# A change to a kernel

A Trainium2 kernel in Tile. Each change is traced through the code before it is run; then its result is given, and at the end why.

## The inputs

From the reference program:

~~~python
D_MODEL = 1024
BATCH = 1
SEQ = 1024
DEPTH = 1
HEAD_DIM = 64
ATTN_Q_HEADS = D_MODEL // (2 * HEAD_DIM)
ATTN_KV_HEADS = ATTN_Q_HEADS // 4
ATTN_GROUP = ATTN_Q_HEADS // ATTN_KV_HEADS
ATTN_WIDTH = ATTN_Q_HEADS * HEAD_DIM
KV_WIDTH = ATTN_KV_HEADS * HEAD_DIM
WINDOW = 128
BLOCK = 128
ROPE_THETA = 500000.0
ROT_DIM = HEAD_DIM // 4
RWKV_HEADS = D_MODEL // (2 * HEAD_DIM)
RWKV_WIDTH = RWKV_HEADS * HEAD_DIM
DECAY_RANK = 64
ICLR_RANK = 64
GATE_RANK = 128
N_BRANCH = 2
D_FF = 4 * D_MODEL
PLE_DIM = 256
NORM_EPS = 1e-6
GN_EPS = 64e-5
O_Q = 0
O_K = O_Q + ATTN_WIDTH
O_V = O_K + KV_WIDTH
O_RWKV = O_V + KV_WIDTH
RWKV_COLS = 3 * RWKV_WIDTH + DECAY_RANK + ICLR_RANK + GATE_RANK
O_GATE = O_RWKV + RWKV_COLS
IN_COLS = O_GATE + N_BRANCH * D_MODEL
kernel_name = 'hybrid_swa_rwkv7_encoder'
_drawn_inputs = setup_inputs
def setup_inputs(seed: int = 0) -> dict:
    key = jax.random.key(seed)
    ks = jax.random.split(key, 32)
    f32 = jnp.float32
    L = DEPTH
    def nrm(k, shape, scale):
        return jax.random.normal(k, shape, f32) * scale
    def gain(k, shape):
        return 1.0 + 0.05 * jax.random.normal(k, shape, f32)
    return {
        'x': nrm(ks[0], (BATCH, SEQ, D_MODEL), 1.0),
        'p': nrm(ks[1], (DEPTH, BATCH, SEQ, PLE_DIM), 1.0),
        'norm_mix': gain(ks[2], (L, D_MODEL)),
        'w_in': nrm(ks[3], (L, D_MODEL, IN_COLS), D_MODEL ** -0.5),
        'shift_mu': jax.random.uniform(ks[4], (L, RWKV_COLS), f32),
        'q_norm': gain(ks[5], (L, HEAD_DIM)),
        'k_norm': gain(ks[6], (L, HEAD_DIM)),
        'sink': nrm(ks[7], (L, ATTN_Q_HEADS), 0.5),
        'w0': jax.random.uniform(ks[8], (L, 2, RWKV_WIDTH), f32, minval=-6.0, maxval=1.0),
        'w2': nrm(ks[9], (L, 2, DECAY_RANK, RWKV_WIDTH), 0.1),
        'a0': nrm(ks[10], (L, 2, RWKV_WIDTH), 0.5),
        'a2': nrm(ks[11], (L, 2, ICLR_RANK, RWKV_WIDTH), ICLR_RANK ** -0.5),
        'g2': nrm(ks[12], (L, GATE_RANK, RWKV_WIDTH), GATE_RANK ** -0.5),
        'k_k': 0.85 + 0.05 * jax.random.normal(ks[13], (L, RWKV_WIDTH), f32),
        'k_a': gain(ks[14], (L, RWKV_WIDTH)),
        'r_k': nrm(ks[15], (L, 2, RWKV_HEADS, HEAD_DIM), 0.1),
        'lnx_w': gain(ks[16], (L, RWKV_WIDTH)),
        'lnx_b': nrm(ks[17], (L, RWKV_WIDTH), 0.02),
        'w_up_attn': nrm(ks[18], (L, ATTN_WIDTH, D_MODEL), ATTN_WIDTH ** -0.5),
        'w_up_rwkv': nrm(ks[19], (L, RWKV_WIDTH, D_MODEL), RWKV_WIDTH ** -0.5),
        'w_out': nrm(ks[20], (L, D_MODEL, D_MODEL), D_MODEL ** -0.5),
        'norm_ffn': gain(ks[21], (L, D_MODEL)),
        'w_ff1': nrm(ks[22], (L, D_MODEL, D_FF), D_MODEL ** -0.5),
        'w_ff2': nrm(ks[23], (L, D_FF, D_MODEL), D_FF ** -0.5),
        'norm_ple': gain(ks[24], (L, D_MODEL)),
        'w_ple_gate': nrm(ks[25], (L, D_MODEL, D_MODEL), D_MODEL ** -0.5),
        'w_ple': nrm(ks[26], (L, PLE_DIM, D_MODEL), PLE_DIM ** -0.5),
    }
def setup_inputs(seed=0):
    import zlib
    import numpy as np
    out = dict(_drawn_inputs(seed))
    spreads = {}
    factors = {'q_norm': 8.0,
     'k_norm': 8.0,
     'sink': 8.0,
     'w2': 4.656,
     'k_k': 3.871,
     'k_a': 3.558,
     'lnx_w': 3.877,
     'lnx_b': 8.0,
     'norm_ple': 26.988}
    for name, (base, spread) in spreads.items():
        noise = np.random.default_rng([zlib.crc32(name.encode()), seed]).standard_normal(out[name].shape)
        drawn = base * np.exp(spread * noise) if base else spread * noise
        out[name] = __import__('jax').numpy.asarray(drawn.astype(out[name].dtype))
    for name, factor in factors.items():
        out[name] = (out[name] * factor).astype(out[name].dtype)
    return out
~~~

## The kernel

This version passes the check below. Parts that the changes do not touch are left out, as marked.

~~~python
from contextlib import ExitStack
import numpy as np
import concourse.bass as bass
import concourse.tile as tile
from concourse import mybir
from concourse._compat import with_exitstack
F32 = mybir.dt.float32
F32R = mybir.dt.float32r
AF = mybir.ActivationFunctionType
ALU = mybir.AluOpType
AX = mybir.AxisListType
PSUM = bass.MemoryType.PSUM
DRAM = bass.MemoryType.DRAM
P = 128
T = 1024
DM = 1024
NT = T // P
KT = DM // P
C = 64
NCH = T // C
NP = 4
NH = 8
ND = 2
# ... lines 24 to 42 left out
NAT = (0, 1)
WQP = (0, 2, 4)
WQPIN = 8
N1AT = 5
# ... lines 47 to 54 stand in the diff
_n = 0
for _name, _w in (("mu", 14), ("w0", 8), ("a0", 8), ("k_k", 4), ("k_a", 4), ("r_k", 8), ("lnx_w", 4), ("lnx_b", 4)):
    PC[_name] = _n
    _n += _w
NPC = _n
def shape_constants():
    i = np.arange(P)
    one = np.zeros((P, P), np.float32)
    one[(i[:, None] // 64) == (i[None, :] // 64)] = 1.0
    gm = np.zeros((P, ND, P), np.float32)
# ... lines 65 to 72 left out
    inv = np.power(np.float32(500000.0), -np.arange(8, dtype=np.float32) * np.float32(2.0) / np.float32(16))
# ... lines 74 to 109 left out
def block_kernel(ctx: ExitStack, tc: tile.TileContext, I: dict, out: bass.AP):
    nc = tc.nc
    def pool(stack, name, bufs=1, **kw):
        return stack.enter_context(tc.tile_pool(name=name, bufs=bufs, reuse_waits="tile", **kw))
    G = pool(ctx, "glob")
    DR = pool(ctx, "dram", space=DRAM)
    def const(name, shape):
        t_ = G.tile(shape, F32, name=name)
        nc.sync.dma_start(t_, I[name])
        return t_
    ra_d = DR.tile([ND, NCH, P, NP, P], F32, name="ra_d")
    bk_d = DR.tile([ND, NCH, P, NP, P], F32, name="bk_d")
    v_d = DR.tile([T, NH * 64], F32, name="v_d")
    sg_d = DR.tile([P, T], F32, name="sg_d")
    bv_d = DR.tile([NP, P, T], F32, name="bv_d")
    at_d = DR.tile([P, NP, T], F32, name="at_d")
    g_d = DR.tile([2 * KT, P, T], F32, name="g_d")
    mg_d = DR.tile([KT, P, T], F32, name="mg_d")
    x1_d = DR.tile([T, DM], F32, name="x1_d")
    hid_d = {r: DR.tile([FF // P // 2, P, 512], F32, name="hid_" + r) for r in ("A11", "A12", "A22", "S1", "S2", "S3", "S4")}
# ... lines 130 to 135 stand in the diff
        ms = pl.tile([P, width], F32, name="ms", tag="rs_ms")
        nc.vector.tensor_scalar(out=ms, in0=ss, scalar1=1.0 / n, scalar2=eps, op0=ALU.mult, op1=ALU.add)
        r = pl.tile([P, width], F32, name="rstd", tag="rs_r")
        nc.gpsimd.tensor_tensor(out=r, in0=ms, in1=neghalf.broadcast_to([P, width]), op=ALU.pow)
        return r
    def after(ins, prev):
        tc.add_manual_dep(
            ins.ins, prev.ins.name,
            mybir.DependencyInfo(mybir.DependencyClass.NoSync, mybir.DependencyReason.DATA),
            reason="keep_in_program_order")
    def split(hi, lo, src, lo_eng=None, pin=False):
        a = nc.scalar.copy(hi, src)
        b = (lo_eng or nc.vector).tensor_tensor(out=lo, in0=src, in1=hi.bitcast(F32), op=ALU.subtract)
        if pin:
            tc.keep_in_program_order(a)
            tc.keep_in_program_order(b)
    def load_w(pl, tag, src, n, bufs=2, sbufs=2, lo_eng=None, stag=None, parts=1, stages=()):
        k = src.shape[1]
        hi = pl.tile([P, k, n], F32R, name="whi", tag=tag + "_hi", bufs=bufs)
        lo = pl.tile([P, k, n], F32R, name="wlo", tag=tag + "_lo", bufs=bufs)
        step = k // parts
        for i in range(0, k, step):
            spl, stg, sb = stages[(i // step) % len(stages)] if stages else (pl, stag or tag + "_st", sbufs)
            st = spl.tile([P, step, n], F32, name="wst", tag=stg, bufs=sb)
# ... lines 160 to 173 stand in the diff
        n = len(pairs)
        for i, (ah, al, bh, bl) in enumerate(pairs):
            nc.tensor.matmul(ps, ah, bh, start=(i == 0), stop=False)
            nc.tensor.matmul(ps, ah, bl, start=False, stop=False)
            nc.tensor.matmul(ps, al, bh, start=False, stop=(i == n - 1))
    def norm_tile(pl, xt, gain, t, parts=1, pin=False, tag="nt_xs", **kw):
        xs = pl.tile([P, DM], F32, name="xs", tag=tag, **kw)
        ss = pl.tile([P, 1], F32, name="ss", tag="nt_ss")
# ... lines 182 to 191 left out
    def transpose_steps(pp, tag, xs, hi_of, lo_of, nk=KT, bufs=2, pin=False):
        for q in range(0, nk, 4):
            w = min(4, nk - q)
            tp = pp.tile([P, 4, P], F32, name="tp", tag=tag, bufs=bufs)
# ... lines 196 to 200 left out
        for _ in transpose_steps(*a, **kw):
# ... lines 202 to 206 left out
    Hh, Hl = [None, None], [None, None]
    for i, ph in ((1, PH1), (0, PH0)):
        Hh[i] = ph.tile([P, KT, 512], F32R, name=f"hh{i}")
        Hl[i] = ph.tile([P, KT, 512], F32R, name=f"hl{i}")
    w_in = I["w_in"].rearrange("(k p) n -> p k n", p=P)
    def proj_steps(c0):
        hi, lo = load_w(PW, "w", w_in[:, :, c0:c0 + P], P, parts=2)
        for h in range(2):
            ps = PMM.tile([P, 512], F32, name="mm", tag="mm", bufs=2)
            mm3(ps, [(hi[:, k, :], lo[:, k, :], Hh[h][:, k, :], Hl[h][:, k, :]) for k in range(KT)])
# ... lines 217 to 228 stand in the diff
            yield
    QW = pool(sQ, "wqkv")
    PMM = pool(sMM, "psA", space=PSUM, side="right")
    with ExitStack() as s0:
# ... lines 233 to 239 left out
        def load_wq(k, eng):
            st = QW.tile([P, 768], F32, name="wqs", bufs=3) if k not in (3, 4) else QW.tile([P, 768], F32, name="wqs", tag="qkv", bufs=2)
            eng.dma_start(st, w_in[:, k, 0:768])
            hi = QW.tile([P, 768], F32R, name=f"wqh{k}")
            lo = QW.tile([P, 768], F32R, name=f"wql{k}")
# ... lines 245 to 247 left out
        ident = const("ident", [P, P])
# ... lines 249 to 278 left out
        parts = []
        def heads(t):
            q2, k4 = parts[t]
            for q in range(3):
                tp = PT0.tile([P, 4, P], F32, name="qtp", tag="tp0", bufs=2)
                for j in range(4):
                    src = q2[:, 4 * q + j, :, :] if q < 2 else k4[:, j // 2, j % 2, :, :]
# ... lines 286 to 318 left out
        for t in range(NT):
# ... lines 320 to 322 left out
            if t == NT - 1:
                sA.close()
                PW = pool(sW, "wA", side="right")
# ... lines 326 to 330 left out
            pss = [PT0.tile([P, 384], F32, name="psq", bufs=4) for _ in range(2)]
# ... lines 332 to 362 left out
            ps = PMM.tile([P, 512], F32, name="mm", tag="mm", bufs=2)
# ... lines 364 to 372 left out
        for _ in h6:
# ... lines 374 to 382 left out
        for _ in h7:
# ... lines 384 to 387 left out
    gmask = const("gmask", [P, ND, P])
# ... lines 389 to 391 left out
    one64_r = G.tile([P, P], F32R, name="one64_r")
    Dt = G.tile([P, ND, NP, NCH], F32, name="Dt")
    def col(name, j):
        return pc[:, PC[name] + j:PC[name] + j + 1]
    with ExitStack() as s1:
        A1 = pool(s1, "prep")
        PX = pool(s1, "psx", space=PSUM)
        one = A1.tile([P, P], F32, name="one", tag="kk", bufs=1)
# ... lines 400 to 427 left out
        def shifted(c0, mi, pss=None, pin=False):
# ... lines 429 to 438 left out
            sm = A1.tile([P, T], F32, name="sm", bufs=1)
# ... lines 440 to 465 left out
        def sums2(w, src):
# ... lines 467 to 476 left out
            pss = []
# ... lines 478 to 483 left out
        def add_bonus(p, rk, vz):
# ... lines 485 to 488 left out
            for q in range(2):
                tp = PX.tile([P, 4, P], F32, name="vtp", tag="px", bufs=6)
# ... lines 491 to 504 left out
        def proj_with(c0, hooks):
            hi, lo = load_w(PW, "w", w_in[:, :, c0:c0 + P], P, parts=2)
            pss, i = [], 0
            for h in range(2):
                ps = PMM.tile([P, 512], F32, name="mm", tag="mm", bufs=2)
# ... lines 510 to 516 left out
        for p in range(NP):
# ... lines 518 to 537 left out
            for d in range(ND):
# ... lines 539 to 543 left out
                Lc = th.rearrange("p (c t) -> p c t", t=C)
# ... lines 545 to 558 left out
                def ch(x):
# ... lines 560 to 574 left out
                else:
                    nc.vector.scalar_tensor_tensor(out=rk, in0=kd, scalar=col("r_k", NP + p), in1=rk, op0=ALU.mult, op1=ALU.add)
                    nc.vector.tensor_tensor(out=rk, in0=rk, in1=rz, op=ALU.mult)
                nc.sync.dma_start(ra_d[d, :, :, p, :].rearrange("c q x -> q c x"), ra.rearrange("q c a t -> q c (a t)"))
                nc.sync.dma_start(bk_d[d, :, :, p, :].rearrange("c q x -> q c x"), bk.rearrange("q c a t -> q c (a t)"))
            bonus = add_bonus(p, rk, vz)
# ... lines 581 to 589 stand in the diff
        nc.sync.dma_start(V, va_d.rearrange("(t q) c -> q t c", q=P))
        A3 = A2
        sink = A3.tile([P, NH], F32, name="sink")
        getattr(nc, BQ).dma_start(sink, I["qkn"][:, 640:648].partition_broadcast(P))
        nsink = A3.tile([P, NH], F32, name="nsink")
        nc.vector.tensor_scalar_mul(nsink, sink, -1.0)
        for n in range(NT):
            qT = A3.tile([P, NH, P], F32R, name="qT", bufs=2)
            nc.gpsimd.dma_start(qT, qT_d[n])
            k0, k1 = max(n - 1, 0), min(n + 2, NT)
            nk = k1 - k0
            b0 = k0 - (n - 1)
            pTs = []
            for kv in range(2):
# ... lines 604 to 606 left out
                sums = A3.tile([P, 4], F32, name="sums", bufs=2)
                es = A3.tile([P, 4], F32, name="es", bufs=2)
                sm = A3.tile([P, 4, 3 * P], F32, name="smk", bufs=2)
                for h in range(4):
# ... lines 611 to 613 left out
                    nc.vector.tensor_tensor_reduce(
                        out=sm[:, h, 0:nk * P], in0=sc, in1=band[:, b0:b0 + nk, :].rearrange("p b t -> p (b t)"), scale=1.0,
                        scalar=-3.0e38, op0=ALU.add, op1=ALU.max, accum_out=mx[:, h:h + 1])
                nc.vector.scalar_tensor_tensor(out=nm, in0=mx, scalar=-0.125, in1=nsink[:, hs], op0=ALU.mult, op1=ALU.min)
                nc.vector.tensor_tensor(out=es, in0=sink[:, hs], in1=nm, op=ALU.add)
                nc.scalar.activation(out=es, in_=es, func=AF.Exp)
                for h in range(4):
                    nc.scalar.activation(out=sm[:, h, 0:nk * P], in_=sm[:, h, 0:nk * P], func=AF.Exp, scale=0.125, bias=nm[:, h:h + 1],
                                         accum_out=sums[:, h:h + 1])
                nc.vector.tensor_tensor(out=es, in0=es, in1=sums, op=ALU.add)
                nc.vector.reciprocal(es, es)
# ... lines 625 to 631 stand in the diff
                    if h % 2 == 0:
                        nc.vector.tensor_copy(pT[:, 0:nk, h, :], pt[:, 0:nk, :])
                    else:
                        nc.scalar.copy(pT[:, 0:nk, h, :], pt[:, 0:nk, :])
            po = PA.tile([P, 4, P], F32, name="po", tag="po", bufs=1)
            for j in range(nk):
                for kv in range(2):
                    nc.tensor.matmul(po[kv * 64:kv * 64 + 64], V[:, k0 + j, kv * 64:kv * 64 + 64], pTs[kv][:, j, :, :], start=(j == 0), stop=(j == nk - 1))
# ... lines 640 to 648 stand in the diff
    PB = pool(sPB, "psB", space=PSUM)
    sR, sE, sU = ExitStack(), ExitStack(), ExitStack()
# ... lines 651 to 657 stand in the diff
        UA = epi["UA"] = pool(sU, "ua", side="right")
        for h in range(2):
            hs = slice(512 * h, 512 * h + 512)
            aTh = UA.tile([P, NP, 512], F32R, name="aTh", tag="aTh", bufs=1)
            aTl = UA.tile([P, NP, 512], F32R, name="aTl", tag="aTl", bufs=1)
            for k in range(NP):
                at = UA.tile([P, 512], F32, name="atl", tag="mgt", bufs=2)
                nc.sync.dma_start(at, at_d[:, k, hs])
                split(aTh[:, k, :], aTl[:, k, :], at)
            for m in range(KT):
                st = UA.tile([P, NP, P], F32, name="wust", tag="wu_st", bufs=2)
                for a in range(2):
                    nc.sync.dma_start(st[a * 64:a * 64 + 64], wua[a][:, :, m * P:(m + 1) * P])
                hi = UA.tile([P, NP, P], F32R, name="wuhi", tag="wu_hi", bufs=3)
                lo = UA.tile([P, NP, P], F32R, name="wulo", tag="wu_lo", bufs=3)
                split(hi, lo, st, nc.gpsimd)
# ... lines 674 to 680 stand in the diff
    filler = beside()
    def fill(n=1 << 30):
        for _ in range(n):
            if next(filler, 0) == 0:
                break
    def tset(ap, e):
        v = ap.rearrange("q (a t) -> q a t", a=4)
        return v[:, 1:3, :] if e == 0 else v[:, 0::3, :]
# ... lines 689 to 694 stand in the diff
        rw[e] = (rwh, rwl)
        if e == 0:
            epi["g2"] = E_.tile([P, 512], F32, name="g2")
            nc.sync.dma_start(epi["g2"], I["g2"])
            epi["eps"] = E_.tile([P, 1], F32, name="gne")
            nc.vector.memset(epi["eps"], GN_EPS)
        def parts2(p, src):
            hi, lo = (r.rearrange("q p (a t) -> q p a t", a=2)[:, p] for r in (rwh, rwl))
            split(hi, lo, src)
# ... lines 704 to 711 stand in the diff
        lv = E_.tile([P, NP, 2, 256], F32, name="lv", bufs=1)
        yvs = [tset(y[:, p, :], e) for p in range(NP)]
        yparts, sparts = {}, {}
        for p in range(NP + 2):
            if p > 1:
                last_ln = nc.scalar.activation(out=lv[:, p - 2], in_=mean2(sparts.pop(p - 2)), func=AF.Ln, bias=epi["eps"])
            if 0 < p <= NP:
                yv = yvs[p - 1]
                nc.vector.tensor_tensor(out=yv, in0=yv, in1=mean2(yparts.pop(p - 1)), op=ALU.subtract)
# ... lines 721 to 725 left out
            yield
        for p in range(NP):
# ... lines 728 to 731 left out
            a = nc.scalar.activation(out=rs, in_=lv[:, p], func=AF.Exp, scale=-0.5)
            if EXPIN[e]:
                after(a, last_ln)
# ... lines 735 to 956 stand in the diff
    sX, sO, sPF = ExitStack(), ExitStack(), ExitStack()
    wov = I["w_out"].rearrange("(k p) n -> p k n", p=P)
    wo = {}
    wur = I["w_up_rwkv"].rearrange("(k p) n -> p k n", p=P)
    mTh, mTl = [None, None], [None, None]
    UA = epi["UA"]
    def up_rwkv(e):
        mTh[e] = AC[e].tile([P, KT, 512], F32R, name=f"mh{e}", tag="ab0", bufs=1)
        mTl[e] = AC[e].tile([P, KT, 512], F32R, name=f"ml{e}", tag="ab1", bufs=1)
        for m in range(KT):
            hi, lo = load_w(UA, "wu", wur[:, :, m * P:(m + 1) * P], P, bufs=3, sbufs=2)
            g = UA.tile([P, 2, 256], F32, name="g1t", tag="g1t", bufs=2)
            nc.sync.dma_start(g, tset(g_d[KT + m], e))
# ... lines 970 to 976 stand in the diff
            nc.vector.scalar_tensor_tensor(out=g, in0=g, scalar=1.0, in1=ps, op0=ALU.add, op1=ALU.mult)
            nc.vector.tensor_tensor(out=g, in0=g, in1=mg, op=ALU.add)
            split(mTh[e][:, m, :], mTl[e][:, m, :], g.rearrange("q a t -> q (a t)"))
            yield
    ep, up = epilogue(1), up_rwkv(0)
    for i in range(EPUP[0]):
        next(ep)
    for i, _ in enumerate(up):
        for _ in range(EPUP[1 + i]):
            next(ep, None)
    for _ in ep:
        pass
# ... lines 989 to 994 stand in the diff
    WOS = pool(sWS, "wos")
    def load_wo1(n):
        wo[n] = load_w(WO1, f"wo{n}", wov[:, :, 256 * n:256 * n + 256], 256, bufs=1, parts=2, stages=[(WOS, "wo_st", 3)])
    up = up_rwkv(1)
    for m in range(KT + 1):
# ... lines 1000 to 1002 left out
        next(up, None)
# ... lines 1004 to 1018 left out
    PT = pool(sPF, "psT", space=PSUM, side="right")
# ... lines 1020 to 1032 left out
    def w1_op(p, r):
        st = wraw[p]
        A = {(i, j): st[:, i, 4 * j:4 * j + 4, :] for i in range(2) for j in range(2)}
# ... lines 1036 to 1044 left out
            nc.vector.tensor_tensor(out=s4, in0=A[0, 1], in1=wsum[p, "S2"], op=ALU.subtract)
        src_ = wsum[p, r] if r[0] == "S" else A[int(r[1]) - 1, int(r[2]) - 1]
        hi = W1.tile([P, 4, P], F32R, name="w1h", tag="h" + r, bufs=1)
        lo = W1.tile([P, 4, P], F32R, name="w1l", tag="l" + r, bufs=1)
        split(hi, lo, src_)
        wop[p, r] = hi, lo
    with ExitStack() as s7:
# ... lines 1052 to 1054 left out
        def out_proj(i, ns):
# ... lines 1056 to 1058 left out
            for n in ns:
                nsl = slice(256 * n, 256 * n + 256)
                hi, lo = wo[n]
                ps = PF.tile([P, 256], F32, name="mmo", tag="ff2", bufs=3)
# ... lines 1063 to 1084 left out
        def nf_quads(i):
            for q in range(2):
                tp = PT.tile([P, 4, P], F32, name="tp", tag="tpf", bufs=2)
# ... lines 1088 to 1118 left out
        (_, b12), (_, b22) = nf_quads(4 + j)
# ... lines 1120 to 1134 left out
    SUMS = {"A11": "B11", "S2": "T2", "S1": "T1", "A12": "B21", "S3": "T3", "S4": "B22", "A22": "T4"}
    def bank():
        return PG.tile([P, 512], F32, name="ff1ps", tag="w", bufs=6)
    def product(ps, p, r, start=True):
        ah, al = wop[p, r]
        bh, bl = right[SUMS[r]]
# ... lines 1141 to 1143 left out
    def tmp(name, bufs=1):
# ... lines 1145 to 1247 left out
        hi, lo = (pl.tile([P, 512], F32R, name=x_, bufs=bufs) for x_ in names)
# ... lines 1249 to 1266 left out
    def acc(shape=(P, 512), name="ff2ps"):
        return PH.tile(list(shape), F32, name=name, tag="acc", bufs=8)
    def sum_of(op, a_, b_, out_=None):
        o_ = F2.tile([P, 512], F32, name="tmp", bufs=2) if out_ is None else out_
# ... lines 1271 to 1325 left out
        tl_ = [[F2.tile([P, 4, P], F32R, name="hp", tag=g, bufs=NR2) for g in gs] for gs in (("sh", "sl"), ("th", "tl"))]
# ... lines 1327 to 1329 left out
    for ip, (lr_, rr_, bs, fresh) in enumerate(PRODS):
# ... lines 1331 to 1375 left out
        if ip == 3:
            sB11.close()
            PLEW = pool(sP, "plew")
# ... lines 1379 to 1396 left out
        (pph, ppl), hp = nxt
        nxt = [None, None]
        xv, rows = tok(k)
# ... lines 1400 to 1438 left out
    arrays, I = {}, {}
# ... lines 1440 to 1442 left out
        I[name] = nc.dram_tensor(f"in_{name}_dram", a.shape, mybir.dt.from_np(a.dtype), kind="ExternalInput").ap()
# ... lines 1444 to 1448 left out
~~~

## The check

Each version is built for the chip and then run in the instruction-level simulator with its race detector on. The run must end, and the outputs must be finite and agree with the reference within bounds. A version can fail by a data race, a semaphore race, a deadlock, NaN or inf, wrong values, a read of memory that it has not written, or a refusal by the build. The simulator fills memory that was never written with NaN and refuses most reads of bytes that still belong to an earlier tile. Tile gives a tile its slot at its first write; tiles of one tag take their slots in the order in which the code first writes them, while other ready work may be reordered; a deadlock over slots is found when the kernel is built. The race detector takes semaphore waits and drains, with what follows from them, as order. Queue order serves between TensorE's matmuls and transposes, except in the row-tile case below; on another engine it does not order a compute instruction's write after an earlier compute instruction's read, whatever the distance. It also counts as data races, when nothing orders them, two engines on one PSUM bank and 32-partition quadrant, reads included; two matmuls from different row tiles of one tiling mode into one bank and quadrant; and two Pool instructions in which different Q7 cores both read or both write the same 16 partitions, the cores being counted from each operand's start partition. A wait on an engine's compute instruction covers its earlier compute instructions. Most reads of SBUF or PSUM bytes last written under another tensor's name are refused, padding included.

## Change 1, to the kernel above

~~~diff
--- before.py
+++ after.py
@@ -47,8 +47,10 @@
 SQPIN = (1, 2, 3, 4, 5, 6, 7)
 TPB = 2
 F0 = (28, 28, 28, 28, 40)
-FILL = (96, 2, 0, 2, 7, 12, 6)
-WARM = (1, 1, 3)
+FILL0 = 24
+FILL = (9, 9, 15)
+FILLQ = 8
+QOFF_AT = 4
 GN_EPS = 64e-5
 W_SCALE = -0.5 * float(np.exp(np.float64(-0.5)))
 PC = {}
@@ -130,6 +132,7 @@
     kT_d = DR.tile([P, 2, 2, T], F32R, name="kT_d")
     qT_d = DR.tile([NT, P, NH, P], F32R, name="qT_d")
     va_d = DR.tile([T, P], F32, name="va_d")
+    zi_d = DR.tile([P, 32, 64], F32, name="zi_d")
     neghalf = G.tile([P, 1], F32, name="neghalf")
     nc.vector.memset(neghalf, -0.5)
     def rstd_of(pl, ss, n, width, eps):
@@ -160,14 +163,16 @@
             nc.sync.dma_start(st, src[:, i:i + step])
             split(hi[:, i:i + step], lo[:, i:i + step], st, lo_eng or nc.gpsimd)
         return hi, lo
-    def mm3_steps(ps, pairs):
+    def mmo(*a, **kw):
+        tc.keep_in_program_order(nc.tensor.matmul(*a, **kw))
+    def mm3_steps(ps, pairs, mm=nc.tensor.matmul):
         n = len(pairs)
         for i, (ah, al, bh, bl) in enumerate(pairs):
-            nc.tensor.matmul(ps, ah, bh, start=(i == 0), stop=False)
+            mm(ps, ah, bh, start=(i == 0), stop=False)
             yield
-            nc.tensor.matmul(ps, ah, bl, start=False, stop=False)
+            mm(ps, ah, bl, start=False, stop=False)
             yield
-            nc.tensor.matmul(ps, al, bh, start=False, stop=(i == n - 1))
+            mm(ps, al, bh, start=False, stop=(i == n - 1))
             if i < n - 1:
                 yield
     def mm3(ps, pairs):
@@ -217,12 +222,12 @@
             yield ps
     def proj(c0):
         return list(proj_steps(c0))
-    def gates(h):
+    def gates(h, mm=nc.tensor.matmul):
         for m in range(2 * KT):
             c0 = O_GATE + m * P
             hi, lo = load_w(PW, "w", w_in[:, :, c0:c0 + P], P, parts=2)
             ps = PMM.tile([P, 512], F32, name="gmm", tag="mm", bufs=2)
-            yield from mm3_steps(ps, [(hi[:, k, :], lo[:, k, :], Hh[h][:, k, :], Hl[h][:, k, :]) for k in range(KT)])
+            yield from mm3_steps(ps, [(hi[:, k, :], lo[:, k, :], Hh[h][:, k, :], Hl[h][:, k, :]) for k in range(KT)], mm)
             th = PW.tile([P, 512], F32, name="gth", tag="gth", bufs=2)
             nc.scalar.activation(out=th, in_=ps, func=AF.Tanh, scale=0.5)
             nc.sync.dma_start(g_d[m, :, 512 * h:512 * h + 512], th)
@@ -581,9 +586,88 @@
         fill0(NP - 1, 4)
         for _ in bonus:
             pass
+    NB = 4
+    own = [slice(0, 64), slice(64, 128)]
+    oth = [slice(64, 128), slice(0, 64)]
+    def chunk(s, d):
+        return s if d == 0 else NCH - 1 - s
+    def zi_tile(pl, name):
+        z = pl.tile([P, 32, 64], F32, name=name, bufs=1)
+        nc.gpsimd.memset(z[32:64, :, 0:32], 0.0)
+        nc.gpsimd.memset(z[64:96, :, 32:64], 0.0)
+        return z
+    def low_products(pl, ps_of, b, mm):
+        lt = pl.tile([P, 32, 64], F32, name="lt", bufs=1)
+        for ci in range(NB):
+            s = NB * b + ci
+            la, lb = ([pl.tile([P, NP, 64], F32, name=n, bufs=3) for _ in range(ND)] for n in ("la", "lb"))
+            for d in range(ND):
+                nc.sync.dma_start(la[d], ra_d[d, chunk(s, d)][:, :, 0:64])
+                nc.sync.dma_start(lb[d], bk_d[d, chunk(s, d)][:, :, 64 * d:64 * d + 64])
+            ps = ps_of([P, NH, 64], "lps")
+            for j in range(NP):
+                for q in range(2):
+                    for d in range(ND):
+                        rows = slice(64 * (q ^ d), 64 * (q ^ d) + 64)
+                        l_, r_ = (lb, la) if d == 0 else (la, lb)
+                        mm(ps[own[d], 2 * j + (q ^ d), :], l_[d][rows, j, :], r_[d][rows, j, :], start=True, stop=True)
+            nc.scalar.copy(lt[:, 8 * ci:8 * ci + 8, :], ps)
+        return lt
+    def inverse(pl, lt, zi):
+        Lc = pl.tile([P, 32, 32], F32, name="Lc", tag="inv", bufs=3)
+        for r0 in range(0, P, 32):
+            k = r0 // 32 % 2
+            nc.scalar.copy(Lc[r0:r0 + 32].rearrange("s t p -> s p t"), lt[r0:r0 + 32, :, 32 * k:32 * k + 32])
+        Lp = pl.tile([P, 32, 32], F32, name="Lp", tag="inv", bufs=3)
+        nc.vector.transpose(out=Lp, in_=Lc)
+        Z = pl.tile([P, 32, 32], F32, name="Z", tag="inv", bufs=3)
+        nc.gpsimd.memset(Z, 0.0)
+        nc.gpsimd.memset(Z.rearrange("p r c -> p (r c)")[:, ::33], 1.0)
+        tmp = pl.tile([P, 256], F32, name="tmp", bufs=1)
+        for t in range(31):
+            n, m = 31 - t, t + 1
+            tv = tmp[:, 0:n * m].rearrange("p (n m) -> p n m", m=m)
+            nc.vector.tensor_tensor(
+                out=tv, in0=Lp[:, t + 1:32, t:t + 1].broadcast_to([P, n, m]),
+                in1=Z[:, t:t + 1, 0:m].broadcast_to([P, n, m]), op=ALU.mult)
+            nc.vector.tensor_tensor(out=Z[:, t + 1:32, 0:m], in0=Z[:, t + 1:32, 0:m], in1=tv, op=ALU.add)
+        Zn = pl.tile([P, 32, 32], F32, name="Zn", tag="inv", bufs=3)
+        Zt = pl.tile([P, 32, 32], F32, name="Zt", tag="inv", bufs=3)
+        nc.vector.transpose(out=Zn.rearrange("r p c -> r c p"), in_=Z.rearrange("p r c -> p c r"))
+        nc.vector.transpose(out=Zt.rearrange("c p r -> c r p"), in_=Z)
+        for r0, src_ in ((0, Zt), (32, Zt), (64, Zn), (96, Zn)):
+            k = r0 // 32 % 2
+            nc.scalar.copy(zi[r0:r0 + 32, :, 32 * k:32 * k + 32], src_[r0:r0 + 32])
+        return Zn, Zt
+    def inverse_off(pl, ps_of, lt, zz, zi, mm, between):
+        Zn, Zt = zz
+        g = [slice(32 * k, 32 * k + 32) for k in range(4)]
+        Q = pl.tile([P, 32, 32], F32, name="Q", tag="inv", bufs=3)
+        qss = [ps_of([P, 16, 32], "qps") for _ in range(2)]
+        for i in range(32):
+            for r in (0, 2):
+                mm(qss[i // 16][g[r + 1], i % 16, :], lt[g[r], i, 32:64], Zn[g[r], i, :], start=True, stop=True)
+        for hp, qs in enumerate(qss):
+            for r in (1, 3):
+                nc.scalar.copy(Q[g[r], 16 * hp:16 * hp + 16, :], qs[g[r]])
+        between()
+        qss = [ps_of([P, 16, 32], "qps") for _ in range(2)]
+        for i in range(32):
+            mm(qss[i // 16][g[0], i % 16, :], Q[g[1], i, :], Zt[g[1], i, :], start=True, stop=True)
+            mm(qss[i // 16][g[3], i % 16, :], Zt[g[3], i, :], Q[g[3], i, :], start=True, stop=True)
+        for hp, qs in enumerate(qss):
+            nc.scalar.copy(zi[g[0], 16 * hp:16 * hp + 16, 32:64], qs[g[0]])
+            nc.scalar.copy(zi[g[3], 16 * hp:16 * hp + 16, 0:32], qs[g[3]])
+    sI0 = ExitStack()
+    BI0 = pool(sI0, "inv0")
     with ExitStack() as s2:
         A2 = pool(s2, "att")
         PA = pool(s2, "psatt", space=PSUM)
+        def ps_att(shape, name):
+            return PA.tile(shape, F32, name=name, tag="tp", bufs=3)
+        zi0 = zi_tile(BI0, "zi")
+        lt0 = low_products(BI0, ps_att, 0, nc.tensor.matmul)
+        zz0 = inverse(BI0, lt0, zi0)
         band = A2.tile([P, 3, P], F32, name="band")
         getattr(nc, BQ).dma_start(band, I["band"])
         V = A2.tile([P, NT, P], F32, name="V")
@@ -625,7 +709,10 @@
                 pT = A3.tile([P, 3, 4, P], F32, name="pT", bufs=3)
                 pTs.append(pT)
                 for h in range(4):
-                    nc.vector.tensor_scalar_mul(sm[:, h, 0:nk * P], sm[:, h, 0:nk * P], es[:, h:h + 1])
+                    if h % 2:
+                        nc.scalar.activation(out=sm[:, h, 0:nk * P], in_=sm[:, h, 0:nk * P], func=AF.Copy, scale=es[:, h:h + 1])
+                    else:
+                        nc.vector.tensor_scalar_mul(sm[:, h, 0:nk * P], sm[:, h, 0:nk * P], es[:, h:h + 1])
                     pt = PA.tile([P, 3, P], F32, name="pt", tag="tp", bufs=3)
                     for j in range(nk):
                         nc.tensor.transpose(pt[:, j, :], sm[:, h, j * P:(j + 1) * P], ident)
@@ -640,9 +727,13 @@
             at = A3.tile([P, 4, P], F32, name="at", bufs=1)
             nc.scalar.copy(at, po)
             nc.sync.dma_start(at_d[:, :, n * P:(n + 1) * P], at)
+            if n == QOFF_AT:
+                inverse_off(BI0, ps_att, lt0, zz0, zi0, nc.tensor.matmul, lambda: None)
+                nc.sync.dma_start(zi_d, zi0)
         with tc.high_priority(offset=-LOW):
             for _ in gates0:
                 pass
+    sI0.close()
     sH0.close()
     y = PY.tile([P, NP, T], F32, name="y", tag="yk")
     sB, sPB, sM = ExitStack(), ExitStack(), ExitStack()
@@ -651,7 +742,7 @@
     epi = {}
     wua = I["w_up_attn"].rearrange("(a k p) n -> a p k n", a=2, p=64)
     def beside():
-        yield from gates(1)
+        yield from gates(1, mmo)
         sW.close()
         sH1.close()
         epi["RWA"] = pool(sR, "rwA", side="right")
@@ -674,7 +765,7 @@
                 g = UA.tile([P, 512], F32, name="gta", tag="g1t", bufs=2)
                 nc.sync.dma_start(g, g_d[m, :, hs])
                 ps = PMM.tile([P, 512], F32, name="uaps", tag="mm", bufs=2)
-                yield from mm3_steps(ps, [(hi[:, k, :], lo[:, k, :], aTh[:, k, :], aTl[:, k, :]) for k in range(NP)])
+                yield from mm3_steps(ps, [(hi[:, k, :], lo[:, k, :], aTh[:, k, :], aTl[:, k, :]) for k in range(NP)], mmo)
                 nc.vector.scalar_tensor_tensor(out=g, in0=g, scalar=1.0, in1=ps, op0=ALU.add, op1=ALU.mult)
                 nc.sync.dma_start(mg_d[m, :, hs], g)
                 yield
@@ -689,6 +780,7 @@
     rw = [None, None]
     def epilogue(e):
         E_ = epi["E"]
+        mm = mmo if e == 0 else nc.tensor.matmul
         rp = epi["RWA"] if e == 0 else epi["UA"]
         rwh = rp.tile([P, NP, 512], F32R, name=f"rwh{e}", tag="aTh", bufs=1)
         rwl = rp.tile([P, NP, 512], F32R, name=f"rwl{e}", tag="aTl", bufs=1)
@@ -704,8 +796,8 @@
             return hi, lo
         def mean2(parts):
             ps = PB.tile([P, 2, 256], F32, name="mups", tag="gps", bufs=2)
-            nc.tensor.matmul(ps, one64_r, parts[0], start=True, stop=False)
-            nc.tensor.matmul(ps, one64_r, parts[1], start=False, stop=True)
+            mm(ps, one64_r, parts[0], start=True, stop=False)
+            mm(ps, one64_r, parts[1], start=False, stop=True)
             return ps
         sge = E_.tile([P, 2, 256], F32, name="sge", bufs=1)
         nc.sync.dma_start(sge, tset(sg_d, e))
@@ -735,222 +827,167 @@
             nc.vector.tensor_tensor(out=rs, in0=yv, in1=rs, op=ALU.mult)
             nc.vector.scalar_tensor_tensor(out=rs, in0=rs, scalar=col("lnx_w", p), in1=bv, op0=ALU.mult, op1=ALU.add)
             ps = PB.tile([P, 2, 256], F32, name="gps2", tag="gps", bufs=2)
-            nc.tensor.matmul(ps, epi["g2"][:, p * P:(p + 1) * P], sge, start=True, stop=True)
+            mm(ps, epi["g2"][:, p * P:(p + 1) * P], sge, start=True, stop=True)
             nc.vector.scalar_tensor_tensor(out=rs, in0=rs, scalar=col("lnx_b", p), in1=ps, op0=ALU.add, op1=ALU.mult)
             split(rwh[:, p, :], rwl[:, p, :], rs.rearrange("q a t -> q (a t)"))
             yield
-    NB = 4
     AC = [None, None]
-    AC[1] = pool(sM, "act1")
     AC[0] = pool(sM, "act0")
     B = pool(sB, "chunks")
     sBI = ExitStack()
-    BP = pool(sBI, "prod")
+    BP = pool(sB, "prod")
     BI = pool(sBI, "inv")
-    gm = [[AC[i].tile([P, NB, NH, P], F32, name=f"gm{i}{d}", tag=f"ab{d}", bufs=1) for d in range(ND)] for i in range(2)]
+    gm = [AC[0].tile([P, NB, NH, P], F32, name=f"gm{d}", tag=f"ab{d}", bufs=1) for d in range(ND)]
+    zi = [zi_tile(B, f"zi{i}") for i in range(2)]
+    nc.sync.dma_start(zi[0], zi_d)
     Sb = [[B.tile([P, ND, 2, 2, 64], F32, name=f"Sb{g}{i}") for i in range(2)] for g in range(2)]
-    for t_ in Sb[0] + Sb[1]:
+    Wt = [B.tile([P, ND, 4, 64], F32, name=f"Wt{g}") for g in range(2)]
+    rms = [BP.tile([P, 2, NP, P], F32, name=f"rm{i}") for i in range(2)]
+    for t_ in Sb[0] + Sb[1] + Wt + rms:
         nc.gpsimd.memset(t_, 0.0)
     Sc = [None, None]
-    own = [slice(0, 64), slice(64, 128)]
-    oth = [slice(64, 128), slice(0, 64)]
+    ch_ra, ch_tm, ch_uv = {}, {}, {}
+    def ps_gps(shape, name):
+        return PB.tile(shape, F32, name=name, tag="gps", bufs=2)
     def products(s, d):
-        b, ci = divmod(s, NB)
-        c = s if d == 0 else NCH - 1 - s
-        r_ = BP.tile([P, NP, P], F32, name="rap", bufs=2)
-        nc.sync.dma_start(r_, ra_d[d, c])
+        c = chunk(s, d)
+        rm = rms[d]
+        for q in range(2):
+            nc.sync.dma_start(rm[own[q], q], ra_d[d, c][own[q]])
         b_ = BP.tile([P, NP, P], F32, name="bkp", bufs=2)
         nc.sync.dma_start(b_, bk_d[d, c])
-        pss = [PB.tile([P, NP, P], F32, name="gps", tag="gps", bufs=2) for _ in range(2)]
-        for j in range(NP):
-            for q in range(2):
-                rows = slice(q * 64, q * 64 + 64)
-                tc.keep_in_program_order(
-                    nc.tensor.matmul(pss[q][:, j, :], b_[rows, j, :], r_[rows, j, :], start=True, stop=True))
-            fill(WARM[1])
-        for q in range(2):
+        for h in range(2):
+            ps = ps_gps([P, 2, 2, P], "gps")
+            for j in range(2):
+                mmo(ps[:, j], b_[:, 2 * h + j, :], rm[:, :, 2 * h + j, :], start=True, stop=True)
             nc.vector.tensor_tensor(
-                out=gm[b % 2][d][:, ci, q::2, :], in0=pss[q],
-                in1=gmask[:, d, :].unsqueeze(1).broadcast_to([P, NP, P]), op=ALU.mult)
-    zs = {}
-    def inverse(b):
-        gp = [gm[b % 2][d].rearrange("s c h t -> s (c h) t") for d in range(ND)]
-        Lp = BI.tile([P, 32, 32], F32, name="Lp", tag="inv", bufs=3)
-        for d in range(ND):
-            for k in range(2):
-                r0 = d * 64 + k * 32
-                src = gp[d][r0:r0 + 32, :, k * 32:k * 32 + 32].rearrange("s p t -> s t p")
-                dst = Lp[r0:r0 + 32] if d == 0 else Lp[r0:r0 + 32].rearrange("p s t -> p t s")
-                nc.vector.transpose(out=dst, in_=src)
-        Z = BI.tile([P, 32, 32], F32, name="Z", tag="inv", bufs=3)
-        nc.gpsimd.memset(Z, 0.0)
-        nc.gpsimd.memset(Z.rearrange("p r c -> p (r c)")[:, ::33], 1.0)
-        tmp = BI.tile([P, 256], F32, name="tmp")
-        for t in range(31):
-            n, m = 31 - t, t + 1
-            tv = tmp[:, 0:n * m].rearrange("p (n m) -> p n m", m=m)
-            nc.vector.tensor_tensor(
-                out=tv, in0=Lp[:, t + 1:32, t:t + 1].broadcast_to([P, n, m]),
-                in1=Z[:, t:t + 1, 0:m].broadcast_to([P, n, m]), op=ALU.mult)
-            nc.vector.tensor_tensor(out=Z[:, t + 1:32, 0:m], in0=Z[:, t + 1:32, 0:m], in1=tv, op=ALU.add)
-        Zn = BI.tile([P, 32, 32], F32, name="Zn", tag="inv", bufs=3)
-        Zt = BI.tile([P, 32, 32], F32, name="Zt", tag="inv", bufs=3)
-        nc.vector.transpose(out=Zn.rearrange("r p c -> r c p"), in_=Z.rearrange("p r c -> p c r"))
-        nc.vector.transpose(out=Zt.rearrange("c p r -> c r p"), in_=Z)
-        for d in range(ND):
-            src = Zt if d == 0 else Zn
-            for k in range(2):
-                rows = slice(d * 64 + k * 32, d * 64 + k * 32 + 32)
-                nc.scalar.copy(gp[d][rows, :, k * 32:k * 32 + 32], src[rows])
-        zs[b] = (Zn, Zt)
-    def inverse_off(b):
-        gp = [gm[b % 2][d].rearrange("s c h t -> s (c h) t") for d in range(ND)]
-        Zn, Zt = zs[b]
-        f_l, b_l = slice(0, 32), slice(96, 128)
-        f_q, b_q = slice(32, 64), slice(64, 96)
-        Q = BI.tile([P, 32, 32], F32, name="Q", tag="inv", bufs=3)
-        for hp in range(2):
-            qs = PB.tile([P, 16, 32], F32, name="qps", tag="gps", bufs=2)
-            for j in range(16):
-                i = 16 * hp + j
-                mm = nc.tensor.matmul(qs[f_q, j, :], gp[0][f_l, i, 32:64], Zn[f_l, i, :], start=True, stop=True)
-                if i == 0:
-                    tc.keep_in_program_order(mm)
-                nc.tensor.matmul(qs[b_q, j, :], gp[1][b_l, i, 0:32], Zt[b_l, i, :], start=True, stop=True)
-                if j % 4 == 3:
-                    fill(WARM[2])
-            nc.scalar.copy(Q[f_q, 16 * hp:16 * hp + 16, :], qs[f_q])
-            nc.scalar.copy(Q[b_q, 16 * hp:16 * hp + 16, :], qs[b_q])
-        for hp in range(2):
-            qs = PB.tile([P, 16, 32], F32, name="qps", tag="gps", bufs=2)
-            for j in range(16):
-                i = 16 * hp + j
-                nc.tensor.matmul(qs[f_l, j, :], Q[f_q, i, :], Zt[f_q, i, :], start=True, stop=True)
-                nc.tensor.matmul(qs[b_l, j, :], Q[b_q, i, :], Zn[b_q, i, :], start=True, stop=True)
-                if j % 4 == 3:
-                    fill(WARM[2])
-            nc.scalar.copy(gp[0][f_l, 16 * hp:16 * hp + 16, 32:64], qs[f_l])
-            nc.scalar.copy(gp[1][b_l, 16 * hp:16 * hp + 16, 0:32], qs[b_l])
-    ch_ra, ch_tm, ch_uv = {}, {}, {}
+                out=gm[d][:, s % NB, 4 * h:4 * h + 4, :], in0=ps.rearrange("p j q t -> p (j q) t"),
+                in1=gmask[:, d, :].unsqueeze(1).broadcast_to([P, 4, P]), op=ALU.mult)
     def operands(s):
-        cd = (s, NCH - 1 - s)
         for d in range(ND):
             r_ = B.tile([P, NP, P], F32, name="rac", bufs=4)
-            nc.sync.dma_start(r_, ra_d[d, cd[d]])
+            nc.sync.dma_start(r_, ra_d[d, chunk(s, d)])
+            if s > 0:
+                for j in range(NP):
+                    nc.scalar.activation(out=r_[:, j, :], in_=r_[:, j, :], func=AF.Copy, scale=Dt[:, d, j, s - 1:s])
             b_ = B.tile([P, NP, P], F32, name="bkc", bufs=2)
-            nc.sync.dma_start(b_, bk_d[d, cd[d]])
-            tp = PB.tile([P, NP, P], F32, name="tmps", tag="gps", bufs=2)
+            nc.sync.dma_start(b_, bk_d[d, chunk(s, d)])
+            tp = ps_gps([P, NP, P], "tmps")
             for q in range(NP):
-                nc.tensor.transpose(tp[:, q, :], b_[:, q, :], ident)
-            t_ = B.tile([P, NH, 64], F32, name="tm", bufs=4)
+                tc.keep_in_program_order(nc.tensor.transpose(tp[:, q, :], b_[:, q, :], ident))
+            t_ = B.tile([P, NH, 64], F32, name="tm", bufs=3)
             nc.scalar.copy(t_, tp.rearrange("p q (h j) -> p (q h) j", h=2))
             ch_ra[s, d], ch_tm[s, d] = r_, t_
         for g in range(2):
             UV = B.tile([P, ND, 4, 64], F32, name=f"UV{g}", bufs=2)
             for d in range(ND):
-                nc.sync.dma_start(UV[oth[d], d], v_d[cd[d] * C:(cd[d] + 1) * C, 256 * g:256 * g + 256].rearrange("t (h i) -> t h i", i=64))
+                c = chunk(s, d)
+                nc.sync.dma_start(UV[oth[d], d], v_d[c * C:(c + 1) * C, 256 * g:256 * g + 256].rearrange("t (h i) -> t h i", i=64))
                 nc.gpsimd.memset(UV[own[d], d], 0.0)
             ch_uv[s, g] = UV
-    def w_part(s, g):
-        ci, gs, h0, UV = s % NB, gm[(s // NB) % 2], 4 * g, ch_uv[s, g]
-        wp = PB.tile([P, 4, 64], F32, name="wps", tag="ch", bufs=3)
-        for h in range(4):
+    def wa_part(s):
+        wp = PB.tile([P, 2, 4, 64], F32, name="wps", bufs=1)
+        for g in range(2):
+            for h in range(4):
+                for d in range(ND):
+                    mmo(wp[own[d], g, h, :], gm[d][:, s % NB, 4 * g + h, 0:64], ch_uv[s, g][:, d, h, :],
+                        start=g + h == 0, stop=s == 0, skip_group_check=True)
+        return wp
+    def wb_part(s, wp):
+        for g in range(2):
+            if s > 0:
+                for q in range(2):
+                    for d in range(ND):
+                        mmo(wp[own[d], g, 2 * q:2 * q + 2, :], ch_ra[s, d][:, 2 * g + q, 0:64], Sb[g][1 - s % 2][:, d, q, :, :],
+                            start=False, stop=True, skip_group_check=True)
+            nc.vector.tensor_copy(Wt[g][own[0], 0], wp[own[0], g])
+            nc.scalar.copy(Wt[g][own[1], 1], wp[own[1], g])
+    def u_part(s):
+        up = PB.tile([P, 2, 4, 64], F32, name="ups", bufs=1)
+        for g in range(2):
+            for h in range(4):
+                for d in range(ND):
+                    mmo(up[own[d], g, h, :], zi[s // NB % 2][:, 8 * (s % NB) + 4 * g + h, :], Wt[g][:, d, h, :], start=True, stop=True)
+            UV = ch_uv[s, g]
+            nc.vector.tensor_copy(UV[own[0], 0], up[own[0], g])
+            nc.scalar.copy(UV[own[1], 1], up[own[1], g])
+    def s_part(s):
+        sp = PB.tile([P, 2, ND, 2, 64], F32, name="sps", bufs=1)
+        for g in range(2):
             for d in range(ND):
-                nc.tensor.matmul(
-                    wp[own[d], h, :], gs[d][:, ci, h0 + h, 0:64], UV[:, d, h, :],
-                    start=(h == 0), stop=(s == 0), skip_group_check=True)
-        if s > 0:
-            for q in range(2):
-                for d in range(ND):
-                    nc.tensor.matmul(
-                        wp[own[d], 2 * q:2 * q + 2, :], ch_ra[s, d][:, 2 * g + q, 0:64], Sb[g][1 - s % 2][:, d, q, :, :],
-                        start=False, stop=True, skip_group_check=True)
-        Wt = B.tile([P, 4, 64], F32, name=f"Wt{g}", bufs=1)
-        nc.vector.tensor_copy(Wt, wp)
-        return Wt
-    def u_part(s, g, Wt):
-        ci, gs, h0, UV = s % NB, gm[(s // NB) % 2], 4 * g, ch_uv[s, g]
-        up = PB.tile([P, 4, 64], F32, name="ups", tag="ch", bufs=3)
-        for h in range(4):
+                for h in range(4):
+                    mmo(sp[own[h % 2], g, d, h // 2, :], ch_tm[s, d][:, 4 * g + h, :], ch_uv[s, g][:, d, h, :], start=True, stop=True)
+            dec = Dt[:, :, 2 * g:2 * g + 2, s].unsqueeze(3).broadcast_to([P, ND, 2, 64])
+            Tc = sp[:, g]
+            if s > 0:
+                Tc = B.tile([P, ND, 2, 64], F32, name=f"Tc{g}")
+                nc.vector.tensor_tensor(out=Tc, in0=sp[:, g], in1=Sc[g], op=ALU.add)
+            S2 = Sb[g][s % 2]
+            nc.scalar.copy(S2[own[0], :, :, 0, :], Tc[own[0]])
+            nc.vector.tensor_copy(S2[own[1], :, :, 1, :], Tc[own[1]])
+            if s < NCH - 2:
+                Sc[g] = B.tile([P, ND, 2, 64], F32, name=f"Sc{g}", bufs=2)
+                (nc.gpsimd if s > 0 else nc.vector).tensor_tensor(out=Sc[g], in0=Tc, in1=dec, op=ALU.mult)
+    def y_part(s):
+        yp = PB.tile([P, 2, ND, 2, C], F32, name="yps", bufs=1)
+        for g in range(2):
             for d in range(ND):
-                nc.tensor.matmul(up[own[d], h, :], gs[d][own[d], ci, h0 + h, 0:64], Wt[own[d], h, :], start=True, stop=True)
-        nc.vector.tensor_copy(UV[own[0], 0], up[own[0]])
-        nc.scalar.copy(UV[own[1], 1], up[own[1]])
-    def s_part(s, g):
-        h0, UV = 4 * g, ch_uv[s, g]
-        sp = PB.tile([P, ND, 2, 64], F32, name="sps", tag="ch", bufs=3)
+                for q in range(2):
+                    os = [yp[own[e], g, d, q, :] for e in range(2)]
+                    if s > 0:
+                        for e in range(2):
+                            mmo(os[e], Sb[g][1 - s % 2][:, d, q, e, :], ch_ra[s, d][:, 2 * g + q, 64:128], start=True, stop=False)
+                    for e in range(2):
+                        mmo(os[e], ch_uv[s, g][:, d, 2 * q + e, :], gm[d][:, s % NB, 4 * g + 2 * q + e, 64:128], start=(s == 0), stop=True)
         for d in range(ND):
-            for h in range(4):
-                rows = slice((h % 2) * 64, (h % 2) * 64 + 64)
-                nc.tensor.matmul(sp[rows, d, h // 2, :], ch_tm[s, d][:, h0 + h, :], UV[:, d, h, :], start=True, stop=True)
-        S2 = Sb[g][s % 2]
-        dec = Dt[:, :, 2 * g:2 * g + 2, s].unsqueeze(3).broadcast_to([P, ND, 2, 64])
-        Tc = sp
-        if s > 0:
-            Tc = B.tile([P, ND, 2, 64], F32, name=f"Tc{g}", bufs=1)
-            nc.vector.tensor_tensor(out=Tc, in0=sp, in1=Sc[g], op=ALU.add)
-        for q in range(2):
-            rows = slice(q * 64, q * 64 + 64)
-            nc.vector.tensor_tensor(out=S2[rows, :, :, q, :], in0=Tc[rows], in1=dec[rows], op=ALU.mult)
-        Sc[g] = B.tile([P, ND, 2, 64], F32, name=f"Sc{g}", bufs=2)
-        (nc.gpsimd if s > 0 else nc.vector).tensor_tensor(out=Sc[g], in0=Tc, in1=dec, op=ALU.mult)
-    def y_part(s, g):
-        ci, gs, h0, UV = s % NB, gm[(s // NB) % 2], 4 * g, ch_uv[s, g]
-        cd = (s, NCH - 1 - s)
-        yp = PB.tile([P, ND, 2, C], F32, name="yps", tag="yp", bufs=1)
-        for d in range(ND):
-            for q in range(2):
-                os = [yp[e * 64:e * 64 + 64, d, q, :] for e in range(2)]
-                if s > 0:
-                    for e in range(2):
-                        nc.tensor.matmul(os[e], Sb[g][1 - s % 2][:, d, q, e, :], ch_ra[s, d][:, 2 * g + q, 64:128], start=True, stop=False)
-                for e in range(2):
-                    nc.tensor.matmul(os[e], UV[:, d, 2 * q + e, :], gs[d][:, ci, h0 + 2 * q + e, 64:128], start=(s == 0), stop=True)
-        for d in range(ND):
-            yo = y[:, 2 * g:2 * g + 2, cd[d] * C:(cd[d] + 1) * C]
+            c = chunk(s, d)
+            yo = y[:, :, c * C:(c + 1) * C].rearrange("p (g q) t -> p g q t", g=2)
             if s < NCH // 2:
-                nc.scalar.copy(yo, yp[:, d])
+                nc.scalar.copy(yo, yp[:, :, d])
             else:
-                nc.vector.tensor_tensor(out=yo, in0=yo, in1=yp[:, d], op=ALU.add)
-    ahead = {0: (4, 5), 1: (6, 7), 2: (8, 9), 3: (10,), 4: (11,), 6: (12, 13), 7: (14,), 8: (15,)}
-    for s in range(NB):
+                nc.vector.tensor_tensor(out=yo, in0=yo, in1=yp[:, :, d], op=ALU.add)
+    lts, zzs = {}, {}
+    def start_inverse(b):
+        lts[b] = low_products(BI, ps_gps, b, mmo)
+        zzs[b] = inverse(BI, lts[b], zi[b % 2])
+    def end_inverse(b):
+        inverse_off(BI, ps_gps, lts[b], zzs[b], zi[b % 2], mmo, lambda: fill(FILLQ))
+    start_inverse(1)
+    operands(0)
+    for s in range(2):
         for d in range(ND):
             products(s, d)
-    inverse(0)
-    operands(0)
-    fill(FILL[0])
-    inverse_off(0)
+            fill(FILL0 // 4)
+    wb_part(0, wa_part(0))
     ep = None
     for s in range(NCH):
-        b, ci = divmod(s, NB)
-        todo = [(t, d) for t in ahead.get(s, ()) for d in range(ND)]
-        def between(k):
-            for _ in range(min(2 if len(todo) > 2 else 1, len(todo))):
-                products(*todo.pop(0))
-            fill(FILL[k + (0 if s < NCH // 2 else 3)])
-        Wts = [w_part(s, g) for g in range(2)]
-        between(1)
-        for g in range(2):
-            u_part(s, g, Wts[g])
-            fill(WARM[0])
-        between(2)
-        if s < NCH - 1:
-            for g in range(2):
-                s_part(s, g)
+        more = s + 2 < NCH
+        if more:
+            products(s + 2, 0)
+        fill(FILL[0] if more else 2 * FILL[0])
+        u_part(s)
+        if s + 1 < NCH:
             operands(s + 1)
-        for g in range(2):
-            y_part(s, g)
-        between(3)
-        if s in (1, 4, 8):
-            inverse({1: 1, 4: 2, 8: 3}[s])
-        if ci == NB - 1 and s + 1 < NCH:
-            inverse_off(b + 1)
+        fill(FILL[1])
+        if s + 1 < NCH:
+            s_part(s)
+        y_part(s)
+        wp = wa_part(s + 1) if s + 1 < NCH else None
+        if more:
+            products(s + 2, 1)
+        fill(FILL[2] if more else 2 * FILL[2])
+        if s % NB == 2 and s // NB < 3:
+            end_inverse(s // NB + 1)
+            if s // NB < 2:
+                start_inverse(s // NB + 2)
         if s == 11:
             sBI.close()
             epi["E"] = pool(sE, "epi")
             ep = epilogue(0)
         for _ in range(EPS_AT[s - 12] if s > 11 else 0):
             next(ep)
+        if s + 1 < NCH:
+            wb_part(s + 1, wp)
     for _ in ep:
         pass
     fill()
@@ -970,7 +1007,7 @@
             mg = UA.tile([P, 2, 256], F32, name="mgt", tag="mgt", bufs=2)
             nc.sync.dma_start(mg, tset(mg_d[m], e))
             if m % 2:
-                ps = PB.tile([P, 2, 256], F32, name="mmc", tag="ch", bufs=3) if e == 0 else PF.tile([P, 2, 256], F32, name="mmc", tag="ff1", bufs=3)
+                ps = PB.tile([P, 2, 256], F32, name="mmc", tag=("wps", "ups", "sps")[m // 2 % 3], bufs=1) if e == 0 else PF.tile([P, 2, 256], F32, name="mmc", tag="ff1", bufs=3)
             else:
                 ps = PMM.tile([P, 2, 256], F32, name="mmc", tag="mm", bufs=2)
             mm3(ps, [(hi[:, k, :], lo[:, k, :], rw[e][0][:, k, :], rw[e][1][:, k, :]) for k in range(NP)])
@@ -989,6 +1026,7 @@
     sE.close()
     sB.close()
     sPB.close()
+    AC[1] = pool(sM, "act1")
     PF = pool(sPF, "psF", space=PSUM)
     WO1 = pool(sO, "wo1")
     sWS = ExitStack()
~~~

### Trace

**Step 1, the hunks in order.**
- Constants: `FILL`/`WARM` are replaced by `FILL0`, `FILL`, `FILLQ`, `QOFF_AT`.
- New DRAM tile `zi_d` [128, 32, 64].
- `mmo` (a pinned matmul); `mm3_steps` and `gates` take `mm`.
- Before attention: `zi_tile`, `low_products`, `inverse`, `inverse_off`; pool `inv0`; PSUM from `PA` tag `tp`.
- Attention: odd heads scaled on ScalarE; at `n == 4`, `inverse_off` and the store to `zi_d`.
- `beside` and `epilogue` use `mmo`.
- Chunk loop: `gm` once per direction, `zi` twice, `Wt`, `rms`; PSUM tags `gps` (2), `wps`, `ups`, `sps`, `yps` (1 each); new schedule of inverses.
- `up_rwkv` takes tags `wps`/`ups`/`sps`; `AC[1]` opens later.

**Step 2, pinned matmuls and PSUM space.** Passing code already calls `tc.keep_in_program_order` on a matmul. `PB` holds 2 + 4 = 6 banks and `PMM` tag `mm` holds 2, total 8. The tag names in `up_rwkv` match the names given to the untagged tiles. Passing code such as `name=f"wqh{k}"`, one live tile per `k` from one variable `hi`, shows that an untagged tile takes its name as tag. The space fits.

**Step 3, `low_products`, first trip.** `ps = ps_of([P, NH, 64], "lps")` is 8·64·4 = 2048 bytes per partition, exactly one bank. The matmul is `mm(ps[own[d], 2 * j + (q ^ d), :], l_[d][rows, j, :], r_[d][rows, j, :], ...)` with `rows = slice(64 * (q ^ d), ...)`. For `j = 0`:
- q=0, d=0: rows 0-63, output partitions 0-63, slot 0.
- q=0, d=1: rows 64-127, output partitions 64-127, slot 1.
- q=1, d=0: rows 64-127, output partitions 0-63, slot 1.
- q=1, d=1: rows 0-63, output partitions 64-127, slot 0.

Question: do two row tiles write one bank and quadrant? The first and third both write quadrants 0 and 1 of the bank of `ps`, from row tile 0 and row tile 64. Both have K = 64 and M = 64, so the tiling mode is one. The second and fourth do the same on quadrants 2 and 3.

Is there a wait between them? All four read the same `la` and `lb` tiles, whose DMAs were waited for at the first use; nothing is read from `ps` until `nc.scalar.copy(lt[...], ps)` after all 16. The bytes differ, and no other engine stands between. The Trainium skill's PSUM page says that different row tiles cannot access one bank at once and that software must synchronise them; two such writes were measured to raise the collision, with 4 or more fp32 columns (here 64). Tile gives two TensorE instructions queue order only, which does not suffice across row tiles. The interleaving of `d` makes neighbours disjoint in quadrant, but the third still has no wait on the first.

The removed `products` had `pss[q]`, one PSUM tile per row tile; that separation is absent here. This is a data race in the first chunk of `low_products(BI0, ps_att, 0, nc.tensor.matmul)`, and again in each later call.

**Step 4, `inverse_off`.** First pair: rows `g[0]` to output `g[1]`, rows `g[2]` to output `g[3]`. Second: rows 32-63 to output 0-31, rows 96-127 to output 96-127. Each quadrant gets one row tile per PSUM tile, and each pass takes fresh tiles. `copy` reads only the quadrants written. No conflict here.

**Step 5, are `zi` and `Wt` fully written?** The lhsT in `u_part` reads all 128 partitions and 64 columns. Rows 0-31: columns 0-31 from `Zt`, 32-63 from `inverse_off`. Rows 32-63: columns 0-31 by memset, 32-63 from `Zt`. Rows 64-95: `Zn`, then memset. Rows 96-127: columns 0-31 from `inverse_off`, 32-63 from `Zn`. Complete. `Wt[g]` is zeroed whole, then only `own[d]` of direction d is overwritten, so the other half of K contributes zero. `rms` is zeroed likewise. `zi[0]` for block 0 comes whole from `zi_d`, written at `n == 4`.

**Step 6, lifetime of `zi[b % 2]`.** Blocks: s = 0..3 read `zi[0]`, 4..7 `zi[1]`. At s = 2, after `u_part(2)`, the test `s % NB == 2 and s // NB < 3` holds: `end_inverse(1)` completes `zi[1]`, then `start_inverse(2)` runs `inverse(BI, lts[2], zi[0])`, which copies new diagonal blocks over all 32 slots of `zi[0]`. Next comes s = 3: `u_part(3)` reads `zi[3 // 4 % 2]` = `zi[0]`, slots 24-31. Block 0 still needs these slots.

In program order the write precedes the read, so Tile makes the read see block 2's diagonals with block 0's off-diagonals. At s = 6 the same happens: `start_inverse(3)` overwrites `zi[1]` before `u_part(7)`. So chunks 3 and 7 in both directions are solved with a foreign inverse. This is ordered, hence no race, and finite; it gives wrong values on every schedule.

**Step 7, `wa_part`, `wb_part`, states.** `start=g + h == 0` fires once per direction, on quadrants `own[d]`; the later matmuls find bits clear and overwrite, then accumulate in `wb_part`. K is 128 throughout, so there is one row tile. `products(s + 2)` writes slot (s+2) % 4 of `gm`, while s and s+1 are live: no clash. `Sc` stops after s = 13; s = 14 reads the one from 13, and `s_part(15)` is not called. Clean.

**Step 8, remaining operands.** The ScalarE scaling with a [P, 1] `scale=es[...]` is an ordinary activation form. GpSimd only memsets SBUF and multiplies `Tc`, which is an SBUF tile for s > 0; at s = 0 VectorE reads PSUM `sp`. No GpSimd access to PSUM is added.

**Step 9, weighing.** Two faults stand. The row-tile collision of step 3 arises in the first chunk of the first call, before attention, with no wait on any schedule, and the race detector counts it by rule. The overwritten `zi` of step 6 is just as certain but appears only in the output at the end. The forecast is a data race, with wrong values behind it.

Verdict before the run: it fails with a data race (chance of passing: 2 in 100).

### Result

The version failed with a data race.

~~~text
PsumBankConflict: PSUM bank conflict (core 0): PE WRITE(lps_3056) and the earlier PE WRITE(lps_3056) both use PSUM bank 0, partitions 0-31, and nothing orders them: the earlier instruction is PE instruction #1551 and engine PE is only synchronized with PE instructions through #1512. PSUM collision: two Tensor Engine matmuls from different row tiles (stationary operands at SBUF partitions 0 and 64, tiling mode 64x64) write the same PSUM bank quadrant (partitions 0-63 and 0-63) without ordering. The PE array runs different row tiles of one tiling mode concurrently; on trn2 this is NRT error 1004 (PSUM_COLLISION) at 4 or more fp32 columns per matmul and silently wrong sums at 1-2 columns.
Prior Instruction I-3057 :  PE Matmult wait:S[DVE_49]>=313 out=[dt.float32@lps_3056_set:[[512, 64], [1, 64]]] in=[dt.float32@la_3048_set:[[256, 64], [1, 64]], dt.float32@lb_3050_set:[[256, 64], [1, 64]]] start_tensor_calc=True stop_tensor_calc=True tile_size=(64, 64) tile_position=(0, 0) 
Current Instruction I-3059 :  PE Matmult out=[dt.float32@lps_3056_set+64:[[512, 64], [1, 64]]] in=[dt.float32@la_3048_set+16384:[[256, 64], [1, 64]], dt.float32@lb_3050_set+16384:[[256, 64], [1, 64]]] start_tensor_calc=True stop_tensor_calc=True tile_size=(64, 64) tile_position=(64, 0) 
~~~

## Trying a fix

Step 3 found this: matmuls I-3057 (row tile 0) and I-3059 (row tile 64) write slots 0 and 1 of lps_3056 in partitions 0-63, unordered. Here, in `low_products`, each row tile gets its own bank. Step 6's early overwrite of zi is mended too, by starting the next inverse one chunk later.

~~~diff
--- before.py
+++ after.py
@@ -605,5 +605,5 @@
                 nc.sync.dma_start(la[d], ra_d[d, chunk(s, d)][:, :, 0:64])
                 nc.sync.dma_start(lb[d], bk_d[d, chunk(s, d)][:, :, 64 * d:64 * d + 64])
-            ps = ps_of([P, NH, 64], "lps")
+            pss = [ps_of([P, NP, 64], "lps") for _ in range(2)]
             for j in range(NP):
                 for q in range(2):
@@ -611,6 +611,7 @@
                         rows = slice(64 * (q ^ d), 64 * (q ^ d) + 64)
                         l_, r_ = (lb, la) if d == 0 else (la, lb)
-                        mm(ps[own[d], 2 * j + (q ^ d), :], l_[d][rows, j, :], r_[d][rows, j, :], start=True, stop=True)
-            nc.scalar.copy(lt[:, 8 * ci:8 * ci + 8, :], ps)
+                        mm(pss[q ^ d][own[d], j, :], l_[d][rows, j, :], r_[d][rows, j, :], start=True, stop=True)
+            for r in range(2):
+                nc.scalar.copy(lt[:, 8 * ci + r:8 * ci + 8:2, :], pss[r])
         return lt
     def inverse(pl, lt, zi):
@@ -979,6 +980,6 @@
         if s % NB == 2 and s // NB < 3:
             end_inverse(s // NB + 1)
-            if s // NB < 2:
-                start_inverse(s // NB + 2)
+        if s % NB == 3 and s // NB < 2:
+            start_inverse(s // NB + 2)
         if s == 11:
             sBI.close()
~~~

Each live PSUM tile has its own bank, so the row tiles no longer meet; reuse waits for the copies. Two tiles per chunk fit the three slots of tp and the two of gps, with no new space. Inverses 2 and 3 now overwrite zi after u_part(3) and u_part(7), and end at s = 6 and 10. Remaining risks are tag tm, whose three slots are claimed by operands(s + 1) before s_part(s) frees one, and SBUF totals that rest on left-out lines. Chance of passing: 66 in 100.

The patched version passed the check.

The pass confirms that the two banks of `pss` clear the row-tile conflict, with the checked values right; it was not run on a chip. That cures the fault and adds only the order that slot reuse brings. Moving `start_inverse` to s = 3 and 7 leaves one chunk fewer between it and its `end_inverse`. No run tested that hunk alone, so step 6's fault rests on the code. The worry over tag `tm` brought no deadlock.

## Why change 1 failed

The deciding rule is in the Trainium skill's PSUM page and in the checker's message: different row tiles of one tiling mode may not write one bank and quadrant unordered, whatever the columns, and queue order does not serve there. The removed `products` was protected by `pss[q]`, one PSUM tile for each row tile.

A chip would be harmed: each matmul writes 64 fp32 columns, and the skill measured error 1004 at 4 or more.

The trace in hindsight. The forecast was right, and step 3 decided it.

One false statement, in step 3: "All four read the same `la` and `lb` tiles". `la` and `lb` are lists with one tile per direction: the first and third matmuls read `la[0]` and `lb[0]`, the second and fourth `la[1]` and `lb[1]`. The conclusion stands.

Step 6's second fault follows from the code, but no run showed it: the first run stopped at the conflict, and the patched version mends both at once.

To carry over. When matmuls on partition halves of their operands are regrouped into one PSUM tile, list the row tile and the output bank and quadrant of each. Two row tiles of one tiling mode may not meet unordered in one bank and quadrant, even at disjoint columns; a wait, an explicit drain or separate PSUM tiles serve.
